# A change to a kernel

A Trainium2 kernel in Tile. Each change is traced through the code before it is run; then its result is given, and at the end why.

## The inputs

From the reference program:

~~~python
D_MODEL = 1024
BATCH = 1
SEQ = 512
DEPTH = 1
N_HEADS_ATTN = 8
HEAD_DIM = 64
V_DIM = 2 * HEAD_DIM
QK_WIDTH = N_HEADS_ATTN * 2 * HEAD_DIM
ATTN_WIDTH = N_HEADS_ATTN * V_DIM
Q_BLOCK = 128
N_BUCKETS = 32
MAX_DISTANCE = 128
CONV_WIDTH = D_MODEL
CONV_K = 3
IN_SPLITS = (QK_WIDTH, 2 * QK_WIDTH, 2 * QK_WIDTH + ATTN_WIDTH,
             2 * QK_WIDTH + ATTN_WIDTH + CONV_WIDTH,
             2 * QK_WIDTH + ATTN_WIDTH + 2 * CONV_WIDTH,
             2 * QK_WIDTH + ATTN_WIDTH + 3 * CONV_WIDTH,
             2 * QK_WIDTH + ATTN_WIDTH + 3 * CONV_WIDTH + D_MODEL)
IN_COLS = 2 * QK_WIDTH + ATTN_WIDTH + 3 * CONV_WIDTH + 2 * D_MODEL
N_GROUPS = 4
EXPERTS_PER_GROUP = 8
N_EXPERTS = N_GROUPS * EXPERTS_PER_GROUP
TOP_K_IN_GROUP = 2
D_EXPERT = 512
EXPERT_BLOCK = 128
LN_EPS = 1e-5
DN_ALPHA = (2 * DEPTH) ** 0.25
DN_BETA = (8 * DEPTH) ** -0.25
kernel_name = "hybrid_diffattn_shortconv_hmoe_deepnorm"
_drawn_inputs = setup_inputs
def setup_inputs(seed: int = 0) -> dict:
    key = jax.random.key(seed)
    ks = jax.random.split(key, 24)
    def nrm(k, shape, scale):
        return jax.random.normal(k, shape, jnp.float32) * scale
    L, D = DEPTH, D_MODEL
    return {
        "x": nrm(ks[0], (BATCH, SEQ, D), 1.0),
        "ln0_g": 1.0 + nrm(ks[1], (D,), 0.02),
        "ln0_b": nrm(ks[2], (D,), 0.02),
        "rel_table": nrm(ks[3], (N_BUCKETS, N_HEADS_ATTN), 0.5),
        "w_in": nrm(ks[4], (L, D, IN_COLS), D ** -0.5),
        "gate_b": nrm(ks[5], (L, 2, D), 0.1),
        "lam_vecs": nrm(ks[6], (L, 4, HEAD_DIM), 0.1),
        "subln_g": 1.0 + nrm(ks[7], (L, V_DIM), 0.02),
        "w_attn_proj": nrm(ks[8], (L, ATTN_WIDTH, D), ATTN_WIDTH ** -0.5),
        "conv_w": nrm(ks[9], (L, CONV_K, CONV_WIDTH), CONV_K ** -0.5),
        "w_conv_proj": nrm(ks[10], (L, CONV_WIDTH, D), CONV_WIDTH ** -0.5),
        "w_out": nrm(ks[11], (L, D, D), D ** -0.5 * DN_BETA),
        "ln1_g": 1.0 + nrm(ks[12], (L, D), 0.02),
        "ln1_b": nrm(ks[13], (L, D), 0.02),
        "w_rg": nrm(ks[14], (L, D, N_GROUPS), D ** -0.5),
        "b_rg": nrm(ks[15], (L, N_GROUPS), 0.01),
        "w_re": nrm(ks[16], (L, D, N_EXPERTS), D ** -0.5),
        "b_re": nrm(ks[17], (L, N_EXPERTS), 0.01),
        "w1": nrm(ks[18], (L, N_EXPERTS, D, D_EXPERT), D ** -0.5),
        "w3": nrm(ks[19], (L, N_EXPERTS, D, D_EXPERT), D ** -0.5),
        "w2": nrm(ks[20], (L, N_EXPERTS, D_EXPERT, D), D_EXPERT ** -0.5 * DN_BETA),
        "ln2_g": 1.0 + nrm(ks[21], (L, D), 0.02),
        "ln2_b": nrm(ks[22], (L, D), 0.02),
    }
def setup_inputs(seed=0):
    import zlib
    import numpy as np
    out = dict(_drawn_inputs(seed))
    spreads = {}
    factors = {'gate_b': 3.258,
     'subln_g': 8.0,
     'b_rg': 192.974,
     'b_re': 21.298,
     'ln2_g': 20.432,
     'ln2_b': 21.196}
    for name, (base, spread) in spreads.items():
        noise = np.random.default_rng([zlib.crc32(name.encode()), seed]).standard_normal(out[name].shape)
        drawn = base * np.exp(spread * noise) if base else spread * noise
        out[name] = __import__('jax').numpy.asarray(drawn.astype(out[name].dtype))
    for name, factor in factors.items():
        out[name] = (out[name] * factor).astype(out[name].dtype)
    return out
~~~

## The kernel

This version passes the check below. Parts that the changes do not touch are left out, as marked.

~~~python
import math
from contextlib import nullcontext
import concourse.bass as bass
from concourse import mybir
F32 = mybir.dt.float32
F32R = mybir.dt.float32r
I32 = mybir.dt.int32
AF = mybir.ActivationFunctionType
ALU = mybir.AluOpType
AX = mybir.AxisListType
PSUM = bass.MemoryType.PSUM
DRAM = bass.MemoryType.DRAM
ENG = mybir.EngineType
P = 128
S = 512
D = 1024
NT = S // P
ND = D // P
H = 8
HD = 64
EPS = 1e-5
SCALE = HD ** -0.5
LAM_INIT = 0.8 - 0.6 * math.exp(0.0)
ALPHA = 2.0 ** 0.25
QO, KO, VO, CBO, CCO, CXO, GAO, GCO = (i * 1024 for i in range(8))
MASKED = 1e30
NE = 32
DE = 512
def trunk(tc, a, out, dbg=None):
    nc = tc.nc
    V, A, T, G, SY = nc.vector, nc.scalar, nc.tensor, nc.gpsimd, nc.sync
    def dump(name, src):
        if dbg and name in dbg:
            SY.dma_start(dbg[name], src)
    pools = {}
    def open_pool(name, **kw):
        pools[name] = tc.tile_pool(name=name, **kw)
        return pools[name].__enter__()
    def close_pool(name):
        pools.pop(name).__exit__(None, None, None)
    def exp_tables():
        tc.keep_in_program_order(A.preload_act_table_set("natural_log_exp_and_others"))
# ... lines 43 to 46 left out
    wc = open_pool("wc", bufs=2, side="right", reuse_waits="tile")
    dr = open_pool("dr", bufs=1, space=DRAM)
    def rsqrt(pool, v, n, tag):
        y = pool.tile([P, n], F32, tag=tag + "y", name=tag + "y")
        t = pool.tile([P, n], F32, tag=tag + "t", name=tag + "t")
        A.activation(y[:], v, AF.Ln)
        first = A.activation(y[:], y[:], AF.Exp, scale=-0.5)
        V.tensor_tensor(t[:], v, y[:], op=ALU.mult)
        V.scalar_tensor_tensor(t[:], t[:], -0.5, y[:], op0=ALU.mult, op1=ALU.mult)
        V.scalar_tensor_tensor(y[:], t[:], 1.5, y[:], op0=ALU.add, op1=ALU.mult)
        return y, first
    def rsqrt_to(pool, y, v, tag):
        t = pool.tile([P, 1], F32, tag=tag + "t", name=tag + "t")
        A.activation(y, v, AF.Ln)
        A.activation(y, y, AF.Exp, scale=-0.5)
        V.tensor_tensor(t[:], v, y, op=ALU.mult)
        V.scalar_tensor_tensor(t[:], t[:], -0.5, y, op0=ALU.mult, op1=ALU.mult)
        V.scalar_tensor_tensor(y, t[:], 1.5, y, op0=ALU.add, op1=ALU.mult)
    pA = open_pool("pA", bufs=2, reuse_waits="tile")
    x_sb = big.tile([P, NT, D], F32, tag="big", name="x_sb")
    cpk = con.tile([P, 384], F32, name="cpk")
# ... lines 68 to 72 left out
    st = big.tile([P, 4096], F32, tag="big", name="st")
    ident = cpk[:, 0:128]
# ... lines 75 to 90 left out
    rel = con.tile([33, H], F32, name="rel")
# ... lines 92 to 95 left out
    wv = {n: a[n].rearrange("o (j p) n -> p (o j) n", p=P)
          for n in ("w_in", "w_attn_proj", "w_conv_proj", "w_out")}
    def parts_of(parts):
        return (slice(0, 4), slice(4, 8)) if parts is chunks[0] else (slice(0, 8),)
    def load(parts):
        raw = wc.tile([P, ND, 256], F32, tag="raw", name="raw")
        c = 0
        for n, c0, w in parts:
            for ks in parts_of(parts):
                SY.dma_start(raw[:, ks, c:c + w], wv[n][:, ks, c0:c0 + w])
            c += w
        return raw
    def split(raw, parts):
        wh = wc.tile([P, ND, 256], F32R, tag="wh", name="wh")
        wl = wc.tile([P, ND, 256], F32R, tag="wl", name="wl")
        for ks in parts_of(parts):
            A.copy(wh[:, ks], raw[:, ks])
            G.tensor_tensor(wl[:, ks], raw[:, ks], wh[:, ks].bitcast(F32), op=ALU.subtract)
        return wh, wl
    chunks = []
    for p2 in range(4):
        chunks.append([("w_in", VO + 256 * p2, 256)])
        for h in (2 * p2, 2 * p2 + 1):
            chunks.append([("w_in", QO + P * h, P), ("w_in", KO + P * h, P)])
            chunks.append([("w_in", CCO + P * h, P), ("w_in", CXO + P * h, P)])
        chunks.append([("w_in", CBO + 256 * p2, 256)])
    for j in range(8):
        chunks.append([("w_in", GAO + P * j, P), ("w_attn_proj", P * j, P)])
    for j in range(8):
        chunks.append([("w_in", GCO + P * j, P), ("w_conv_proj", P * j, P)])
    for c in range(4):
        chunks.append([("w_out", 256 * c, 256)])
    raws, splits = {}, {}
    state = {"next": 0}
    def chunk():
        i = state["next"]
        state["next"] += 1
        for k in (i, i + 1):
            if k < len(chunks) and k not in splits:
                if k not in raws:
                    raws[k] = load(chunks[k])
                if k == 1:
                    with tc.issue_after(shifted.ins):
                        splits[k] = split(raws[k], chunks[k])
                else:
                    splits[k] = split(raws[k], chunks[k])
        if i + 2 < len(chunks):
            raws[i + 2] = load(chunks[i + 2])
        return splits.pop(i)
    ps = open_pool("ps", bufs=2, space=PSUM)
    par = con.tile([P, 74], F32, name="par")
    def col(nm, i=0):
        return par[:, rowat[nm] + i:rowat[nm] + i + 1]
    stats0 = con.tile([P, NT, 3], F32, name="stats0")
    with tc.high_priority():
        for t in range(NT):
            bs = pA.tile([P, 2, 6], F32, tag="bs", name="bs")
# ... lines 153 to 155 left out
            V.bn_aggr(stats0[:, t, 0:2], bs[:])
            V.tensor_scalar(ve, ve, EPS, None, op0=ALU.add)
            rsqrt_to(pA, rs, ve, "l0")
            V.tensor_scalar(x_sb[:, t, :], x_sb[:, t, :], mu, rs, op0=ALU.subtract, op1=ALU.mult)
    pr = ps.tile([P, 512], F32, tag="tr", name="pr")
    T.transpose(pr[:, :73], rows[:73, :], ident[:73, :73])
    V.tensor_copy(par[:, :73], pr[:, :73])
    V.tensor_scalar(par[:, rowat["sg"]:rowat["sg"] + 1], par[:, rowat["sg"]:rowat["sg"] + 1],
                    1.0 - LAM_INIT, None, op0=ALU.mult)
    hTH = big.tile([P, ND, S], F32R, tag="big", name="hTH")
    hTL = big.tile([P, ND, S], F32R, tag="big", name="hTL")
    for j in range(ND):
        pt = ps.tile([P, 512], F32, tag="tr", name="pt")
        for t in range(NT):
            T.transpose(pt[:, t * P:(t + 1) * P], x_sb[:, t, j * P:(j + 1) * P], ident)
        h32 = pA.tile([P, S], F32, tag="e0", name="h32")
        shifted = A.activation(h32[:], pt[:], AF.Identity, bias=col("b0", j), scale=col("g0", j))
        V.tensor_copy(hTH[:, j, :], h32[:])
        turned = V.tensor_tensor(hTL[:, j, :], h32[:], hTH[:, j, :].bitcast(F32), op=ALU.subtract)
    pu = ps.tile([P, 512], F32, tag="s", name="pu", bufs=3)
    pu2 = ps.tile([P, 512], F32, tag="s", name="pu2", bufs=3)
    T.matmul(pu[:H, :512], rel[:], oh[:, 0:512], start=True, stop=True)
    T.matmul(pu2[:H, :128], rel[:], oh[:, 512:640], start=True, stop=True)
    u_sb = st[0:H, 1024:1664]
    with tc.issue_after(shifted.ins):
        A.copy(u_sb[:, 0:512], pu[:H, :512])
        A.copy(u_sb[:, 512:640], pu2[:H, :128])
    u_dr = dr.tile([H, 640], F32, name="u_dr")
    G.dma_start(u_dr[:], u_sb)
    lp = st[:, 1664:1792].rearrange("p (k d) -> p k d", k=2)
    ls = st[:, 1792:1794]
    nlam = con.tile([P, 1], F32, name="nlam")
    with tc.issue_after(turned.ins):
        V.tensor_tensor(lp, lv[:, 0:4:2, :], lv[:, 1:4:2, :], op=ALU.mult)
    V.tensor_reduce(ls, lp, axis=AX.X, op=ALU.add)
    A.activation(ls, ls, AF.Exp)
    V.tensor_tensor(nlam[:], ls[:, 1:2], ls[:, 0:1], op=ALU.subtract)
    V.tensor_scalar(nlam[:], nlam[:], LAM_INIT, None, op0=ALU.subtract)
    def dense(out_ps, w, c0, xh, xl, n=S):
        wh, wl = w
        for k in range(ND):
            for i, (l, r) in enumerate(((wh, xh), (wh, xl), (wl, xh))):
                T.matmul(out_ps, l[:, k, c0:c0 + P], r[:, k, :],
                         start=k == 0 and i == 0, stop=k == ND - 1 and i == 2)
    onTH = big.tile([P, H, S], F32R, tag="big", name="onTH")
    onTL = big.tile([P, H, S], F32R, tag="big", name="onTL")
    yTH = big.tile([P, ND, S], F32R, tag="big", name="yTH")
    yTL = big.tile([P, ND, S], F32R, tag="big", name="yTL")
    def values(p2):
        wh, wl = chunk()
        vH = pA.tile([P, NT, 2 * P], F32R, tag="vH", name="vH")
        vL = pA.tile([P, NT, 2 * P], F32R, tag="vL", name="vL")
        for t2 in range(2):
            pv = ps.tile([P, 2, 256], F32, tag="zd", name="pv")
            for tt in range(2):
                t = t2 * 2 + tt
                terms = [(k, l, r) for k in range(ND) for l, r in ((hTH, wh), (hTL, wh), (hTH, wl))]
                if p2 == 0:
                    terms.sort(key=lambda x: x[2] is wl)
                for i, (k, l, r) in enumerate(terms):
                    T.matmul(pv[:, tt, :], l[:, k, t * P:(t + 1) * P], r[:, k, :],
                             start=i == 0, stop=i == len(terms) - 1)
            hs = vH[:, 2 * t2:2 * t2 + 2, :]
            A.copy(hs, pv[:])
            V.tensor_tensor(vL[:, 2 * t2:2 * t2 + 2, :], pv[:], hs.bitcast(F32), op=ALU.subtract)
        return vH, vL
    def queries_keys(h):
        w = chunk()
        q0 = pA.tile([P, S], F32R, tag="q0", name="q0")
        q1 = pA.tile([P, S], F32R, tag="q1", name="q1")
        k0 = pA.tile([P, S], F32R, tag="k0", name="k0")
        k1 = pA.tile([P, S], F32R, tag="k1", name="k1")
        kl = pA.tile([P, S], F32R, tag="kl", name="kl")
        lo, hi = slice(0, 64), slice(64, 128)
        pq = ps.tile([P, S], F32, tag="zd", name="pq")
        dense(pq[:], w, 0, hTH, hTL)
        A.mul(q0[lo], pq[lo], -SCALE)
        A.mul(q1[hi], pq[hi], -SCALE)
        V.scalar_tensor_tensor(q0[hi], pq[lo], -SCALE, q0[lo].bitcast(F32), op0=ALU.mult, op1=ALU.subtract)
        V.scalar_tensor_tensor(q1[lo], pq[hi], -SCALE, q1[hi].bitcast(F32), op0=ALU.mult, op1=ALU.subtract)
        pk = ps.tile([P, S], F32, tag="zd", name="pk")
        dense(pk[:], w, P, hTH, hTL)
        A.copy(k0[lo], pk[lo])
        A.copy(k1[hi], pk[hi])
        A.copy(k0[hi], pk[lo])
        A.copy(k1[lo], pk[hi])
        V.tensor_tensor(kl[lo], pk[lo], k0[lo].bitcast(F32), op=ALU.subtract)
        V.tensor_tensor(kl[hi], pk[hi], k1[hi].bitcast(F32), op=ALU.subtract)
        return (q0, k0, 0), (q1, k1, 64), kl
    def attention(h, v, qk):
        vH, vL = v
        kl = qk[2]
        bt = pA.tile([P, S], F32, tag="bt", name="bt", bufs=1)
        src = u_dr[h:h + 1, 0:1]
        SY.dma_start(bt[:], bass.AP(tensor=src.tensor, offset=src.offset, ap=[[1, P], [1, S]]))
        po = ps.tile([P, NT, P], F32, tag="o", name="po", bufs=1)
        ss = pA.tile([P, NT], F32, tag="ss", name="ss")
        s1 = pA.tile([P, NT], F32, tag="s1", name="s1")
        for i in range(NT):
            w = (i + 1) * P
            pr, sums = [], []
            for s, (q, k, b0) in enumerate(qk[:2]):
                psc = ps.tile([P, S], F32, tag="s", name="psc", bufs=3)
                T.matmul(psc[:, :w], q[:, i * P:(i + 1) * P], k[:, :w], start=True, stop=False)
                T.matmul(psc[:, :w], q[b0:b0 + 64, i * P:(i + 1) * P], kl[b0:b0 + 64, :w],
                         start=False, stop=True)
                e = pA.tile([P, S], F32, tag=f"e{s}", name=f"e{s}")
                mn = pA.tile([P, 1], F32, tag=f"mn{s}", name=f"mn{s}")
                V.tensor_tensor_reduce(e[:, :w], psc[:, :w], bt[:, 0:w][:, ::-1], 1.0, 3e38,
                                       op0=ALU.add, op1=ALU.min, accum_out=mn[:])
                sm = s1[:, i:i + 1] if s == 0 else pA.tile([P, 1], F32, tag="s2", name="s2")[:]
                A.activation(e[:, :w], e[:, :w], AF.Exp, bias=mn[:], scale=-1.0, accum_out=sm)
                pr.append(e)
                sums.append(sm)
            c = pA.tile([P, 1], F32, tag="c", name="c")
            V.reciprocal(c[:], sums[1])
            V.scalar_tensor_tensor(c[:], c[:], nlam[:], sums[0], op0=ALU.mult, op1=ALU.mult)
            V.scalar_tensor_tensor(pr[0][:, :w], pr[1][:, :w], c[:], pr[0][:, :w], op0=ALU.mult, op1=ALU.add)
            pt = ps.tile([P, 512], F32, tag="tr", name="pt")
            for kt in range(i + 1):
                T.transpose(pt[:, kt * P:(kt + 1) * P], pr[0][:, kt * P:(kt + 1) * P], ident)
            ah = pA.tile([P, S], F32R, tag="ah", name="ah")
            al = pA.tile([P, S], F32R, tag="al", name="al")
            A.copy(ah[:, :w], pt[:, :w])
            V.tensor_tensor(al[:, :w], pt[:, :w], ah[:, :w].bitcast(F32), op=ALU.subtract)
            for kt in range(i + 1):
                ks, vs = slice(kt * P, (kt + 1) * P), slice(h % 2 * P, (h % 2 + 1) * P)
                for n, (l, r) in enumerate(((ah, vH), (al, vH), (ah, vL))):
                    T.matmul(po[:, i, :], l[:, ks], r[:, kt, vs],
                             start=kt == 0 and n == 0, stop=kt == i and n == 2)
            sq = pA.tile([P, P], F32, tag="sq", name="sq", bufs=1)
            A.activation(sq[:], po[:, i, :], AF.Square, accum_out=ss[:, i:i + 1])
        v = pA.tile([P, NT], F32, tag="v", name="v")
        V.scalar_tensor_tensor(v[:], s1[:], EPS, s1[:], op0=ALU.mult, op1=ALU.mult)
        V.scalar_tensor_tensor(v[:], ss[:], 1.0 / P, v[:], op0=ALU.mult, op1=ALU.add)
        f, _ = rsqrt(pA, v[:], NT, "rm")
        on = pA.tile([P, NT, P], F32, tag="e1", name="on")
        V.tensor_tensor(on[:], po[:], f[:].unsqueeze(2).to_broadcast([P, NT, P]), op=ALU.mult)
        pt = ps.tile([P, 512], F32, tag="tr", name="pt")
        for t in range(NT):
            T.transpose(pt[:, t * P:(t + 1) * P], on[:, t, :], ident)
        A.activation(onTH[:, h, :], pt[:], AF.Copy, scale=col("sg"))
        V.scalar_tensor_tensor(onTL[:, h, :], pt[:], col("sg"), onTH[:, h, :].bitcast(F32),
                               op0=ALU.mult, op1=ALU.subtract)
    def conv_in(w):
        pcc = ps.tile([P, S], F32, tag="zd", name="pcc")
        pcx = ps.tile([P, S], F32, tag="zd", name="pcx")
        dense(pcc[:], w, 0, hTH, hTL)
        dense(pcx[:], w, P, hTH, hTL)
        u = pA.tile([P, S + 2], F32, tag="u", name="u", bufs=1)
        A.copy(u[:, 2:], pcc[:])
        V.memset(u[:, 0:2], 0.0)
        V.tensor_tensor(u[:, 2:], pcx[:], u[:, 2:], op=ALU.mult)
        return u
    def conv(j, u):
        y = pA.tile([P, S], F32, tag="y", name="y")
        A.activation(y[:], u[:, 2:], AF.Copy, scale=col("cw", 16 + j))
        V.scalar_tensor_tensor(y[:], u[:, 1:S + 1], col("cw", 8 + j), y[:], op0=ALU.mult, op1=ALU.add)
        V.scalar_tensor_tensor(y[:], u[:, 0:S], col("cw", j), y[:], op0=ALU.mult, op1=ALU.add)
        return y
    for p2 in range(4):
        v = values(p2)
        ys = []
        for h in (2 * p2, 2 * p2 + 1):
            attention(h, v, queries_keys(h))
            ys.append(conv(h, conv_in(chunk())))
        w = chunk()
        for n, y in enumerate(ys):
            j = 2 * p2 + n
            pcb = ps.tile([P, S], F32, tag="zd", name="pcb")
            dense(pcb[:], w, n * P, hTH, hTL)
            V.tensor_tensor(y[:], pcb[:], y[:], op=ALU.mult)
            A.copy(yTH[:, j, :], y[:])
            V.tensor_tensor(yTL[:, j, :], y[:], yTH[:, j, :].bitcast(F32), op=ALU.subtract)
    if dbg:
        dump("onTH", onTH[:].bitcast(F32))
        dump("onTL", onTL[:].bitcast(F32))
        dump("hTH", hTH[:].bitcast(F32))
        dump("hTL", hTL[:].bitcast(F32))
# ... lines 335 to 341 left out
    g1 = pW.tile([P, 2, D], F32, name="g1")
# ... lines 343 to 345 left out
    wr = pC.tile([P, S], F32, tag="sg", name="wr")[:, 0:36 * ND].rearrange("p (j n) -> p j n", n=36)
    A.dma_start(wr[:, :, 0:4], a["w_rg"].rearrange("o (j p) n -> p (o j) n", p=P))
    A.dma_start(wr[:, :, 4:36], a["w_re"].rearrange("o (j p) n -> p (o j) n", p=P))
    gbT = con2.tile([P, 2, ND], F32, name="gbT")
    A.dma_start(gbT[:, 0, :], a["ln1_g"].rearrange("o (p j) -> p (o j)", p=P))
    A.dma_start(gbT[:, 1, :], a["ln1_b"].rearrange("o (p j) -> p (o j)", p=P))
    br = pW.tile([P, 36], F32, name="br")
    A.dma_start(br[:, 0:4], a["b_rg"].partition_broadcast(P))
    A.dma_start(br[:, 4:36], a["b_re"].partition_broadcast(P))
    trir = pW.tile([P, 2, P], F32R, name="trir")
    V.memset(trir[:, 1, :].bitcast(F32), 1.0)
    A.copy(trir[:, 0, :], cpk[:, P:2 * P])
    wg = pW.tile([P, ND, 36], F32, name="wg")
    wsum = pW.tile([P, 2, 36], F32, name="wsum")
# ... lines 360 to 363 left out
    cs = pW.tile([P, 2, 36], F32, name="cs")
    ps = open_pool("psB", bufs=2, space=PSUM, reuse_waits="tile")
    m1 = big2.tile([P, ND, S], F32, tag="big2", name="m1")
    hres = big2.tile([P, NT, D], F32, tag="big2", name="hres")
    for t in range(NT):
        A.dma_start(hres[:, t, :], xv[:, t, :])
    def gated(j, n, xh, xl):
        w = chunk()
        pg = ps.tile([P, S], F32, tag="z0", name="pg")
        po = ps.tile([P, S], F32, tag="z1", name="po")
        dense(pg[:], w, 0, hTH, hTL)
        dense(po[:], w, P, xh, xl)
        sg = pC.tile([P, S], F32, tag="sg", name="sg")
        A.activation(sg[:], pg[:], AF.Sigmoid, bias=col("gb", 8 * n + j))
        return sg, po
    for j in range(ND):
        sg, po = gated(j, 0, onTH, onTL)
        V.tensor_tensor(m1[:, j, :], po[:], sg[:], op=ALU.mult)
    pcs = ps.tile([P, 2, 36], F32, tag="cs", name="pcs", bufs=1)
# ... lines 383 to 385 left out
    mTs = [big.tile([P, 2, 2, ND, P], F32R, tag="big", name=f"mT{i}") for i in range(2)]
    gbc = pC.tile([P, 2, D], F32, tag="gbc", name="gbc", bufs=1)
# ... lines 388 to 390 left out
        sg, po = gated(j, 1, yTH, yTL)
# ... lines 392 to 416 left out
    def halves(tiles):
        return [t[:, 2048 * i:2048 * i + 2048] for t in tiles for i in range(2)]
    def chunk_ring(tags):
        return [wc.tile([P, 2048], F32, tag=g, name="ring" + g)[:] for g in tags]
    h1H = big.tile([P, NT, ND, P], F32R, tag="big", name="h1H")
    h1L = big.tile([P, NT, ND, P], F32R, tag="big", name="h1L")
    ring = halves([big.tile([P, 4096], F32, tag="big", name=f"ring{n}") for n in range(2)]
                  + [big2.tile([P, 4096], F32, tag="big2", name="ring4")])
    NRING = 15
    loaded = {"n": 1}
    def place(k):
        return ring[(k - 1) % NRING] if k else first[:]
    def load_one(k):
        SY.dma_start(place(k).rearrange("p (j f) -> p j f", j=wsrc[k].shape[1]), wsrc[k])
    def load_weights(upto):
        while loaded["n"] < min(upto, len(wsrc)):
            load_one(loaded["n"])
            loaded["n"] += 1
    def weights(n):
        h = [place(6 * n + i) for i in range(6)]
        up_ = [x.rearrange("p (j f) -> p j f", j=4) for x in h[:4]]
        dn_ = [x.rearrange("p (j f) -> p j f", j=2) for x in h[4:]]
        return ([up_[j // 4 * 2][:, j % 4, :] for j in range(ND)],
                [up_[j // 4 * 2 + 1][:, j % 4, :] for j in range(ND)],
                [dn_[j // 2][:, j % 2, :] for j in range(4)])
    pD = open_pool("pD", bufs=2, reuse_waits="tile")
    ps = open_pool("psE", bufs=1, space=PSUM, reuse_waits="tile")
# ... lines 444 to 446 left out
    def small(shape, nm, dt=F32):
        return pD.tile([P] + shape, dt, name=nm, bufs=1)
    def bc(ap, shape):
        return ap.to_broadcast([P] + shape)
# ... lines 451 to 453 left out
    rk = con2.tile([P, NT, NE], F32, name="rk")
    cnt = con2.tile([P, 4], I32, name="cnt")
    cntf = con2.tile([P, NE], F32, name="cntf")
    cmx = con2.tile([P, 1], I32, name="cmx")
    ghl = con2.tile([P, NT, NE, 2], F32R, name="ghl")
    def router(t, f):
        hrT = pD.tile([P, 4, P], F32, tag="hrT", name="hrT")
        pt = ps.tile([P, 512], F32, tag="c", name="pt", bufs=2)
# ... lines 462 to 467 left out
        def products():
            plg = ps.tile([P, 4, 64], F32, tag="h", name="plg")
            for jj in range(4):
                T.matmul(plg[:, 0, 0:36], hrT[:, jj, :], wg[:, 4 * f + jj, :], start=jj == 0, stop=jj == 3)
            return plg[:, 0, 0:36]
        return products
    def statistics(t):
        mv, sh = pD.tile([P, 2], F32, name=f"mv{t}", bufs=1), pD.tile([P, 1], F32, name=f"sh{t}", bufs=1)
        V.bn_aggr(mv[:], st1[:, t, :, :])
        ve = pD.tile([P, 1], F32, tag="ve", name="ve")
        V.tensor_scalar(ve[:], mv[:, 1:2], EPS, None, op0=ALU.add)
        rs, tiles[t]["exp"] = rsqrt(pD, ve[:], 1, f"l1{t}")
        V.scalar_tensor_tensor(sh[:], mv[:, 0:1], -1.0, rs[:], op0=ALU.mult, op1=ALU.mult)
        return mv, rs, sh
    def normed(t, rs, sh):
        ht = hres[:, t, :]
        A.activation(ht, ht, AF.Identity, bias=sh[:], scale=rs[:])
    def in_parts(t):
        hp = hres[:, t, :].rearrange("p (q j) -> p j q", j=ND)
        for hf in range(2):
            js = slice(4 * hf, 4 * hf + 4)
            A.copy(h1H[:, t, js, :], hp[:, js, :])
        for hf in range(2):
            js = slice(4 * hf, 4 * hf + 4)
            eng = V if (t, hf) == (3, 1) else G
            with tc.issue_after(tiles[3]["sel"].ins) if eng is V else nullcontext():
                low = eng.tensor_tensor(h1L[:, t, js, :], hp[:, js, :], h1H[:, t, js, :].bitcast(F32), op=ALU.subtract)
            if eng is G:
                tiles[t]["low"] = low
    def route(t, plg, mv, rs):
        lt, gt_, et = lg[:, t, :], lg[:, t, 0:4], lg[:, t, 4:36].rearrange("p (g k) -> p g k", g=4)
        gd, g1x = pD.tile([P, 4], F32, tag="gd", name="gd"), pD.tile([P, 1], F32, tag="g1x", name="g1x")
        em, s1 = pD.tile([P, 4, 8], F32, tag="em", name="em"), pD.tile([P, 8], F32, tag="s1", name="s1")
        V.scalar_tensor_tensor(lt, cs[:, 0, :], mv[:, 0:1], lg0[:, t, :], op0=ALU.mult, op1=ALU.add)
        V.tensor_tensor(lt, plg, lt, op=ALU.add)
# ... lines 503 to 514 left out
        V.scalar_tensor_tensor(asg[:, t, :].rearrange("p (g k) -> p g k", g=4), bc(cc[:, t, :].unsqueeze(1), [4, 8]),
                               c8[:, t, 1:2], gs, op0=ALU.is_ge, op1=ALU.mult)
    def gather_sel(rcols, iot, n, gt, t=slice(0, NT)):
        k = len(range(NT)[t])
        return V.tensor_tensor(gt[:, t, :n, :], bc(rcols[:, t].unsqueeze(3), [k, n, 64]),
                               bc(iot.unsqueeze(1).unsqueeze(1), [k, n, 64]), op=ALU.is_equal)
    def gather_part(gt, hf, n, px, t):
        for i, h in enumerate((h1H, h1L)):
            T.matmul(px[:64 * n], gt[:, t, :n, :], h[:, t, 4 * hf:4 * hf + 4, :],
                     start=t == 0 and i == 0, stop=t == NT - 1 and i == 1)
    def sel_tile():
        return con2.tile([P, NT, 2, 64], F32R, tag="gt", name="gt")
    def project(c, t, wh, wl, between=()):
        pd = ps.tile([P, 512], F32, tag="p1", name="pd", bufs=2)[:, 0:256]
        between = dict(between)
        for k in range(ND):
            for i, (l, r) in enumerate(((0, wh), (1, wh), (0, wl))):
                T.matmul(pd, mTs[t // 2][:, l, t % 2, k, :], r[:, k, :],
                         start=k == 0 and i == 0, stop=k == ND - 1 and i == 2)
            if k in between:
                between[k]()
        hs = hres[:, t, c * 256:(c + 1) * 256]
        V.scalar_tensor_tensor(hs, hs, ALPHA, pd, op0=ALU.mult, op1=ALU.add)
        V.bn_stats(st1[:, t, c, :], hs)
    for c in range(3):
        wh, wl = chunk()
# ... lines 541 to 547 left out
    wh, wl = chunk()
    ring += chunk_ring(("raw", "wh", "wl"))
    load_weights(11)
    tiles = [{} for _ in range(NT)]
    px0 = [ps.tile([P, 512], F32, tag="x", name="px", bufs=2) for _ in range(2)]
    prk = ps.tile([P, 512], F32, tag="p2", name="prk")[:, 0:3 * NE].rearrange("p (t e) -> p t e", t=3)
    gt0 = sel_tile()
    ge, gp, e2, ga = small([NT, 4], "ge"), small([NT], "gp"), small([NT], "e2"), small([NT, 2], "ga")
    def turned_(t):
        x = tiles[t]
        x["router"] = router(t, 1)
        x["stats"] = statistics(t)
        for n in ((0,), (1,), (), (2, 3))[t]:
            normed(n, *tiles[n]["stats"][1:])
            if n < NT - 1:
                in_parts(n)
    def routed(t):
        x = tiles[t]
        route(t, x["router"](), *x["stats"][:2])
    def before(t):
        out = prk[:, t, :] if t < 3 else ps.tile([P, 4, 64], F32, tag="h", name="prk3")[:, 0, 0:NE]
        for n in range(t):
            T.matmul(out, trir[:, 1, :], asg[:, n, :], start=n == 0, stop=False)
        return out
    def listed(t, out=None):
        out = before(t) if out is None else out
        T.matmul(out, trir[:, 0, :], asg[:, t, :], start=t == 0, stop=True)
        V.scalar_tensor_tensor(rk[:, t, :], out, 1.0, asg[:, t, :].bitcast(F32), op0=ALU.add, op1=ALU.mult)
        tiles[t]["sel"] = gather_sel(rk[:, :, 0:9:8], iota, 2, gt0, slice(t, t + 1))
    def warm(n, src):
        for _ in range(n):
            spare = ps.tile([P, 512], F32, tag="c", name="spare", bufs=2)
            T.matmul(spare[:], ident, src, start=True, stop=True)
    def gathered(t, hf):
        gather_part(gt0, hf, 2, px0[hf], t)
    with tc.manual_schedule(engines={ENG.PE, ENG.Activation}):
        project(3, 0, wh, wl)
        project(3, 1, wh, wl, {1: lambda: turned_(0), 6: lambda: routed(0)})
        ring += halves([big.tile([P, 4096], F32, tag="big", name="ring2")])
# ... lines 587 to 598 left out
        pcn = ps.tile([P, 512], F32, tag="p1", name="pcn", bufs=2)[:, 0:NE]
# ... lines 600 to 614 left out
    first = wc.tile([P, 2048], F32, tag="wl", name="first")
    load_one(0)
    ring += chunk_ring(("wh",)) + halves([big.tile([P, 4096], F32, tag="big", name="ring3")])
# ... lines 618 to 639 left out
        gate = small([NT, NE], "gate")
# ... lines 641 to 655 left out
    ysb = [None, pE.tile([P, 2, 512], F32R, name="ysb1", bufs=1)]
    sels = [None, pE.tile([P, S], F32R, name="sel1", bufs=1)]
    selc = pE.tile([P, S], F32R, name="selc", bufs=1)
    xg = pE.tile([P, 2, 512], F32, tag="xg", name="xg", bufs=1)
    xT0 = pE.tile([P, ND, P], F32, name="xT0", bufs=1)
    ysb[0] = pE.tile([P, 2, 512], F32R, name="ysb0", bufs=1)
    sels[0] = pE.tile([P, S], F32R, name="sel0", bufs=1)
    acc = hres
    slot = cpk[:, 320:321]
    identr = con2.tile([NE, NE], F32R, name="identr")
    V.tensor_copy(identr[:], cpk[:NE, :NE])
    def gather_out(px, hf, n, xg, apart=True):
        (V.tensor_copy if hf and apart else A.copy)(xg[:64 * n, hf, :], px[:64 * n])
    def gather_turn(xg, n, xT):
        m = 64 * n
        for hf in range(2):
            px = ps.tile([P, 4, P], F32, tag="x", name="px", bufs=2)
# ... lines 673 to 682 left out
    def up(*blocks):
        outs = [ps.tile([P, DE], F32, tag=b[5], name="p1", bufs=2) for b in blocks]
        for j in range(ND):
            for p1, (few, xT, s0, w1, w3, _) in zip(outs, blocks):
                n = 4 if few else 2
                m, wd = P // n, 2 * DE // n
                for g in range(n):
                    c0 = g * wd % DE
                    T.matmul(p1[m * g:m * g + m, 0:wd], xT[:, j, s0:s0 + m], (w1, w3)[2 * g // n][j][:, c0:c0 + wd],
                             start=j == 0, stop=j == ND - 1)
        return outs
    turns = {"n": 0}
    def act(p1, n):
        hh = first[0:64, 1024:1536]
        A.activation(hh[:, :n], p1[0:64, :n], AF.Silu)
        V.tensor_tensor(hh[:, :n], p1[64:128, :n], hh[:, :n], op=ALU.mult)
        return hh
    def turn(hh, n):
        ph = ps.tile([P, 4, 64], F32, tag="h", name="ph")
        turns["n"] += 1
        c0 = 1536 + 256 * (turns["n"] % 2)
        hT = first[:, c0:c0 + 256].rearrange("p (j q) -> p j q", j=4)
        for jj in range(n):
            T.transpose(ph[:, jj, :], hh[:, jj * P:(jj + 1) * P], ident[:64, :64])
        A.copy(hT[:, :n, :], ph[:, :n, :])
        return hT
    def down(hT, w2, y0, y1, gc, tag="p2", bufs=1):
        p2 = ps.tile([P, 512], F32, tag=tag, name="p2", bufs=bufs)
        for j in range(4):
            T.matmul(p2[0:64], hT[:, j, :], w2[j][:, 0:512], start=j == 0, stop=j == 3)
            T.matmul(p2[64:128], hT[:, j, :], w2[j][:, 512:1024], start=j == 0, stop=j == 3)
        parts = ((y0, slice(0, 64), slice(64, 128)), (y1, slice(64, 128), slice(0, 64)))
        for y, h, l in parts:
            A.activation(y[h], p2[h], AF.Copy, scale=gc)
        for y, h, l in parts:
            V.scalar_tensor_tensor(y[l], p2[h], gc, y[h].bitcast(F32), op0=ALU.mult, op1=ALU.subtract)
    def down32(hT, w2, y0, y1, gc, tag="p2", bufs=1, at=((0, 64), (64, 0))):
        p2 = ps.tile([P, 512], F32, tag=tag, name="p2", bufs=bufs)
# ... lines 721 to 724 left out
        parts = []
# ... lines 726 to 733 left out
    rT = con2.tile([NE, S], F32R, name="rT")
    def spread_sel(lhs, slt, sel):
        pb = ps.tile([P, S], F32, tag="c", name="pb", bufs=2)
        T.matmul(pb[:], lhs, rT[:], start=True, stop=True)
        V.tensor_scalar(sel[:], pb[:], slt, None, op0=ALU.is_equal)
    def spread(parts):
        for hf in range(2):
            for t in range(NT):
                pc = ps.tile([P, 512], F32, tag="cx"[t % 2], name="pc", bufs=2)
                for i, (sel, ys) in enumerate(parts):
                    T.matmul(pc[:], sel[:, t * P:(t + 1) * P], ys[hf], start=i == 0, stop=i == len(parts) - 1)
                at = acc[:, t, hf * 512:(hf + 1) * 512]
                V.tensor_tensor(at, pc[:], at, op=ALU.add)
    def row_of(e):
        return bc2(identr[:, e:e + 1], [NE, P])
    def bc2(ap, shape):
        return ap.to_broadcast(shape)
    iota2 = con2.tile([P, 64], F32, name="iota2")
    slot2 = con2.tile([P, 1], F32, name="slot2")
    V.tensor_scalar(iota2[:], iota, 64.0, None, op0=ALU.add)
    V.tensor_scalar(slot2[:], slot, 64.0, None, op0=ALU.add)
    slot3 = con2.tile([P, 1], F32, name="slot3")
    V.tensor_scalar(slot3[:], cpk[:, 321:322], 64.0, None, op0=ALU.add)
    def gate_cols(gt, n, gcols, gc):
        pg = ps.tile([P, 4, 64], F32, tag="h", name="pg")
        for t in range(NT):
            T.matmul(pg[:64 * n, 0, 0:2 * n], gt[:, t, :n, :], gcols[:, t, :, :], start=t == 0, stop=t == NT - 1)
        for i in range(n):
            rows_ = slice(64 * i, 64 * i + 64)
            V.tensor_reduce(gc[rows_], pg[rows_, 0, 2 * i:2 * i + 2], axis=AX.X, op=ALU.add)
    def gather(rcols, gcols, iot, n, xT, gc):
        gt = sel_tile()
        gather_sel(rcols, iot, n, gt)
        xg = pE.tile([P, 2, 512], F32, tag="xg", name="xg", bufs=1)
        for hf in range(2):
            px = ps.tile([P, 512], F32, tag="x", name="px", bufs=2)
            for t in range(NT):
                gather_part(gt, hf, n, px, t)
            gather_out(px, hf, n, xg)
        gate_cols(gt, n, gcols, gc)
        gather_turn(xg, n, xT)
    class block:
        def __init__(self, few, rcols, gcols, iot, slt, lhs, w1, w3, w2, xT):
            self.few, self.w2, self.slt, self.lhs = few, w2, slt, lhs
            self.gc = pE.tile([64, 1], F32, tag="gcw", name="gcw")
            gather(rcols, gcols, iot, 1, xT, self.gc)
            self.up = (few, xT, 0, w1, w3, "x")
        def down(self, p1):
            hh = act(p1, 256 if self.few else DE)
            self.sel = selc
            spread_sel(self.lhs, self.slt, self.sel)
            hT = turn(hh, 2 if self.few else 4)
            self.ys = ys = pE.tile([P, 2, 512], F32R, tag="xg", name="yc", bufs=1)
            if self.few:
                down32(hT, self.w2, ys[:, 0], ys[:, 1], self.gc[:], tag="x", bufs=2, at=((0, 32), (0, 32)))
            else:
                down(hT, self.w2, ys[:, 0], ys[:, 1], self.gc[:], tag="x", bufs=2)
        def add(self):
            k = 64 if self.few else P
            spread([(self.sel[0:k], [self.ys[0:k, 0], self.ys[0:k, 1]])])
    def pair(q, xT, gc):
        es = slice(order[2 * q], order[2 * q] + 9, 8)
        gather(rk[:, :, es], ghl[:, :, es, :], iota, 2, xT, gc)
    def expert(m, e, few, sel, ys, xT, gc, done, nxt, crowd=None):
        w1, w3, w2 = weights(m)
        more = crowd() if crowd is not None else None
# ... lines 800 to 821 left out
    gcs = [pE.tile([P, 1], F32, name=f"gc{i}", bufs=1) for i in range(2)]
    with tc.manual_schedule(engines={ENG.PE}):
# ... lines 824 to 827 left out
        prt = ps.tile([P, 512], F32, tag="c", name="prt", bufs=2)
# ... lines 829 to 834 left out
        for _ in range(2):
            seen = ps.tile([P, DE], F32, tag="p1", name="seen", bufs=2)
# ... lines 837 to 850 left out
        def arm(few, more=None):
            loaded["n"] = had
            crowd = None
            if more is not None:
                def crowd():
                    return block(more, rk[:, :, e:e + 1], ghl[:, :, e:e + 1, :], iota2[:],
                                 (slot3 if more else slot2)[:], row_of(e), *weights(m),
                                 spare)
            expert(m, e, few, sels[n], yss[n], *cur, done, nxt, crowd)
            load_weights(6 * m + 6 + NRING)
# ... lines 861 to 872 left out
    with tc.If(most > 128):
        e1 = pE.tile([P, 1], F32, name="e1", bufs=1)
        V.memset(e1[:], 1.0)
        with tc.For_i(0, NE, 1) as i:
            pick = pE.tile([P, NE], F32, name="pick", bufs=1)
            tmp = first[:, 1024:1024 + NT * NE].rearrange("p (t e) -> p t e", t=NT)
            re, ge_ = pE.tile([P, NT, 1], F32, name="re", bufs=1), pE.tile([P, NT, 1, 2], F32R, name="ge_", bufs=1)
            gef = pE.tile([P, NT, 2], F32, name="gef", bufs=1)
            ce, ci = pE.tile([P, 1], F32, name="ce", bufs=1), pE.tile([P, 1], I32, name="ci", bufs=1)
            lhs = pE.tile([NE, P], F32R, name="lhs", bufs=1)
# ... lines 883 to 894 left out
            with tc.If(n_i > 128):
# ... lines 896 to 901 left out
                iob, slb = pE.tile([P, 64], F32, name="iob", bufs=1), pE.tile([P, 1], F32, name="slb", bufs=1)
# ... lines 903 to 914 left out
    sq = place(6 * NE + 1)
    eps2 = pE.tile([P, 1], F32, name="eps2", bufs=1)
    V.memset(eps2[:], EPS / ALPHA ** 2)
    last = pE.tile([1, 1], F32, name="last", bufs=1)
    A.copy(last[:], yss[1][1][0:1, 0:1].bitcast(F32))
    exp_tables()
    sm, nmu, ve, y, u = (pE.tile([P, NT, 2], F32, name=n, bufs=1) for n in ("sm", "nmu", "ve", "y2", "u2"))
    for t in range(NT):
        for hf in range(2):
            pc = ps.tile([P, 512], F32, tag="cx"[hf], name="pc", bufs=2)
# ... lines 925 to 927 left out
        summed = V.tensor_scalar(nmu[:, t, 0:1], sm[:, t, 0:1], sm[:, t, 1:2], -1.0 / D, op0=ALU.add, op1=ALU.mult)
    for t in range(NT):
        at = acc[:, t, :]
        mt, vt, yt, ut = (x[:, t, 0:1] for x in (nmu, ve, y, u))
        A.activation(sq[:, 1024 * (t % 2):1024 * (t % 2) + 1024], at, AF.Square, bias=mt, accum_out=vt)
        A.activation(yt, vt, AF.Ln, scale=1.0 / D, bias=eps2[:])
        A.activation(yt, yt, AF.Exp, scale=-0.5)
# ... lines 935 to 949 left out
_INS = ["x", "ln0_g", "ln0_b", "rel_table", "w_in", "gate_b", "lam_vecs", "subln_g", "w_attn_proj", "conv_w",
        "w_conv_proj", "w_out", "ln1_g", "ln1_b", "w_rg", "b_rg", "w_re", "b_re", "w1", "w3", "w2", "ln2_g", "ln2_b"]
_OUT = ((1, S, D), "float32")
def kernel(**inputs):
# ... lines 954 to 961 left out
    for n, v in given.items():
        arrays[f"in_{n}_dram"] = v
        args[n] = nc.dram_tensor(f"in_{n}_dram", v.shape, mybir.dt.from_np(v.dtype), kind="ExternalInput").ap()
    out = nc.dram_tensor("out_dram", _OUT[0], mybir.dt.from_np(_np.dtype(_OUT[1])), kind="ExternalOutput").ap()
# ... lines 966 to 969 left out
def bucket_const():
    import numpy as np
    n = np.arange(512)
    nf = np.maximum(n, 1).astype(np.float32)
    large = 16 + (np.log(nf / 16) / math.log(128 / 16) * 16).astype(np.int32)
    b = np.where(n < 16, n, np.minimum(large, 31))
    m = np.zeros((33, 640), np.float32)
    for x in range(512):
        m[b[511 - x], 638 - x] = -1.0
    m[32, :127] = MASKED
    return m
def pack_const():
    import numpy as np
    m = np.zeros((128, 384), np.float32)
    m[:, 0:128] = np.eye(128)
    m[:, 128:256] = np.triu(np.ones((128, 128)), 1)
    m[:, 256:320] = np.arange(64)[None, :] + 1
    m[:, 328:336] = np.arange(8, 0, -1)
    m[:, 336:368] = 4 ** (np.arange(32) % 8)[None, :]
    m[:, 368:376] = np.arange(8, 0, -1) / 16
    m[:, 320] = np.arange(128) % 64 + 1
    m[:, 321] = np.arange(128) % 32 + 1
    return m
~~~

## The check

Each version is built for the chip and then run in the instruction-level simulator with its race detector on. The run must end, and the outputs must be finite and agree with the reference within bounds. A version can fail by a data race, a semaphore race, a deadlock, NaN or inf, wrong values, a read of memory that it has not written, or a refusal by the build. The simulator fills memory that was never written with NaN and refuses most reads of bytes that still belong to an earlier tile. Tile gives a tile its slot at its first write; tiles of one tag take their slots in the order in which the code first writes them, while other ready work may be reordered; a deadlock over slots is found when the kernel is built.

## Change 1, to the kernel above

~~~diff
--- before.py
+++ after.py
@@ -108,17 +108,21 @@
     def split(raw, parts):
         wh = wc.tile([P, ND, 256], F32R, tag="wh", name="wh")
         wl = wc.tile([P, ND, 256], F32R, tag="wl", name="wl")
-        for ks in parts_of(parts):
+        for ks in (slice(0, 4), slice(4, 8)):
             A.copy(wh[:, ks], raw[:, ks])
             G.tensor_tensor(wl[:, ks], raw[:, ks], wh[:, ks].bitcast(F32), op=ALU.subtract)
         return wh, wl
     chunks = []
-    for p2 in range(4):
-        chunks.append([("w_in", VO + 256 * p2, 256)])
-        for h in (2 * p2, 2 * p2 + 1):
-            chunks.append([("w_in", QO + P * h, P), ("w_in", KO + P * h, P)])
-            chunks.append([("w_in", CCO + P * h, P), ("w_in", CXO + P * h, P)])
-        chunks.append([("w_in", CBO + 256 * p2, 256)])
+    stream = ["V0"]
+    for p2 in range(3):
+        stream += [f"Q{2 * p2}", f"C{2 * p2}", f"V{p2 + 1}", f"Q{2 * p2 + 1}", f"C{2 * p2 + 1}", f"B{p2}"]
+    stream.remove("B2")
+    stream += ["Q6", "Q7", "B2", "C6", "C7", "B3"]
+    for what in stream:
+        n = int(what[1])
+        chunks.append({"V": [("w_in", VO + 256 * n, 256)], "B": [("w_in", CBO + 256 * n, 256)],
+                       "Q": [("w_in", QO + P * n, P), ("w_in", KO + P * n, P)],
+                       "C": [("w_in", CCO + P * n, P), ("w_in", CXO + P * n, P)]}[what[0]])
     for j in range(8):
         chunks.append([("w_in", GAO + P * j, P), ("w_attn_proj", P * j, P)])
     for j in range(8):
@@ -157,7 +161,7 @@
             V.tensor_scalar(ve, ve, EPS, None, op0=ALU.add)
             rsqrt_to(pA, rs, ve, "l0")
             V.tensor_scalar(x_sb[:, t, :], x_sb[:, t, :], mu, rs, op0=ALU.subtract, op1=ALU.mult)
-    pr = ps.tile([P, 512], F32, tag="tr", name="pr")
+    pr = ps.tile([P, 512], F32, tag="tr", name="pr", bufs=2)
     T.transpose(pr[:, :73], rows[:73, :], ident[:73, :73])
     V.tensor_copy(par[:, :73], pr[:, :73])
     V.tensor_scalar(par[:, rowat["sg"]:rowat["sg"] + 1], par[:, rowat["sg"]:rowat["sg"] + 1],
@@ -165,15 +169,15 @@
     hTH = big.tile([P, ND, S], F32R, tag="big", name="hTH")
     hTL = big.tile([P, ND, S], F32R, tag="big", name="hTL")
     for j in range(ND):
-        pt = ps.tile([P, 512], F32, tag="tr", name="pt")
+        pt = ps.tile([P, 512], F32, tag="tr", name="pt", bufs=2)
         for t in range(NT):
             T.transpose(pt[:, t * P:(t + 1) * P], x_sb[:, t, j * P:(j + 1) * P], ident)
         h32 = pA.tile([P, S], F32, tag="e0", name="h32")
         shifted = A.activation(h32[:], pt[:], AF.Identity, bias=col("b0", j), scale=col("g0", j))
         V.tensor_copy(hTH[:, j, :], h32[:])
         turned = V.tensor_tensor(hTL[:, j, :], h32[:], hTH[:, j, :].bitcast(F32), op=ALU.subtract)
-    pu = ps.tile([P, 512], F32, tag="s", name="pu", bufs=3)
-    pu2 = ps.tile([P, 512], F32, tag="s", name="pu2", bufs=3)
+    pu = ps.tile([P, 512], F32, tag="s", name="pu", bufs=2)
+    pu2 = ps.tile([P, 512], F32, tag="s", name="pu2", bufs=2)
     T.matmul(pu[:H, :512], rel[:], oh[:, 0:512], start=True, stop=True)
     T.matmul(pu2[:H, :128], rel[:], oh[:, 512:640], start=True, stop=True)
     u_sb = st[0:H, 1024:1664]
@@ -191,20 +195,28 @@
     A.activation(ls, ls, AF.Exp)
     V.tensor_tensor(nlam[:], ls[:, 1:2], ls[:, 0:1], op=ALU.subtract)
     V.tensor_scalar(nlam[:], nlam[:], LAM_INIT, None, op0=ALU.subtract)
+    clock = {"now": 0, "due": []}
+    def step(n=1):
+        clock["now"] += n
+        while clock["due"] and clock["due"][0][0] <= clock["now"]:
+            clock["due"].pop(0)[1]()
+    def later(n, fn):
+        clock["due"].append((clock["now"] + n, fn))
+        clock["due"].sort(key=lambda x: x[0])
     def dense(out_ps, w, c0, xh, xl, n=S):
         wh, wl = w
         for k in range(ND):
             for i, (l, r) in enumerate(((wh, xh), (wh, xl), (wl, xh))):
                 T.matmul(out_ps, l[:, k, c0:c0 + P], r[:, k, :],
                          start=k == 0 and i == 0, stop=k == ND - 1 and i == 2)
+            step()
     onTH = big.tile([P, H, S], F32R, tag="big", name="onTH")
     onTL = big.tile([P, H, S], F32R, tag="big", name="onTL")
     yTH = big.tile([P, ND, S], F32R, tag="big", name="yTH")
     yTL = big.tile([P, ND, S], F32R, tag="big", name="yTL")
     def values(p2):
         wh, wl = chunk()
-        vH = pA.tile([P, NT, 2 * P], F32R, tag="vH", name="vH")
-        vL = pA.tile([P, NT, 2 * P], F32R, tag="vL", name="vL")
+        v = pA.tile([P, NT, 2, 2, P], F32R, tag="v", name="v")
         for t2 in range(2):
             pv = ps.tile([P, 2, 256], F32, tag="zd", name="pv")
             for tt in range(2):
@@ -215,10 +227,13 @@
                 for i, (k, l, r) in enumerate(terms):
                     T.matmul(pv[:, tt, :], l[:, k, t * P:(t + 1) * P], r[:, k, :],
                              start=i == 0, stop=i == len(terms) - 1)
-            hs = vH[:, 2 * t2:2 * t2 + 2, :]
-            A.copy(hs, pv[:])
-            V.tensor_tensor(vL[:, 2 * t2:2 * t2 + 2, :], pv[:], hs.bitcast(F32), op=ALU.subtract)
-        return vH, vL
+                    if i % 6 == 5:
+                        step()
+            pq = pv[:].rearrange("p t (h d) -> p t h d", h=2)
+            hs, ls = (v[:, 2 * t2:2 * t2 + 2, :, n, :] for n in range(2))
+            A.copy(hs, pq)
+            V.tensor_tensor(ls, pq, hs.bitcast(F32), op=ALU.subtract)
+        return v
     def queries_keys(h):
         w = chunk()
         q0 = pA.tile([P, S], F32R, tag="q0", name="q0")
@@ -242,20 +257,21 @@
         V.tensor_tensor(kl[lo], pk[lo], k0[lo].bitcast(F32), op=ALU.subtract)
         V.tensor_tensor(kl[hi], pk[hi], k1[hi].bitcast(F32), op=ALU.subtract)
         return (q0, k0, 0), (q1, k1, 64), kl
-    def attention(h, v, qk):
-        vH, vL = v
+    def attention(h, v, qk, when=(4, 9)):
         kl = qk[2]
         bt = pA.tile([P, S], F32, tag="bt", name="bt", bufs=1)
         src = u_dr[h:h + 1, 0:1]
         SY.dma_start(bt[:], bass.AP(tensor=src.tensor, offset=src.offset, ap=[[1, P], [1, S]]))
-        po = ps.tile([P, NT, P], F32, tag="o", name="po", bufs=1)
+        po = ps.tile([P, NT, 2, P], F32, tag="o", name="po", bufs=1)
         ss = pA.tile([P, NT], F32, tag="ss", name="ss")
         s1 = pA.tile([P, NT], F32, tag="s1", name="s1")
-        for i in range(NT):
-            w = (i + 1) * P
+        w_of = [(i + 1) * P for i in range(NT)]
+        probs, parts = {}, {}
+        def scored(i):
+            w = w_of[i]
             pr, sums = [], []
             for s, (q, k, b0) in enumerate(qk[:2]):
-                psc = ps.tile([P, S], F32, tag="s", name="psc", bufs=3)
+                psc = ps.tile([P, S], F32, tag="s", name="psc", bufs=2)
                 T.matmul(psc[:, :w], q[:, i * P:(i + 1) * P], k[:, :w], start=True, stop=False)
                 T.matmul(psc[:, :w], q[b0:b0 + 64, i * P:(i + 1) * P], kl[b0:b0 + 64, :w],
                          start=False, stop=True)
@@ -271,32 +287,47 @@
             V.reciprocal(c[:], sums[1])
             V.scalar_tensor_tensor(c[:], c[:], nlam[:], sums[0], op0=ALU.mult, op1=ALU.mult)
             V.scalar_tensor_tensor(pr[0][:, :w], pr[1][:, :w], c[:], pr[0][:, :w], op0=ALU.mult, op1=ALU.add)
-            pt = ps.tile([P, 512], F32, tag="tr", name="pt")
+            probs[i] = pr[0]
+        def turned(i):
+            w, pr = w_of[i], probs[i]
+            pt = ps.tile([P, 512], F32, tag="tr", name="pt", bufs=2)
             for kt in range(i + 1):
-                T.transpose(pt[:, kt * P:(kt + 1) * P], pr[0][:, kt * P:(kt + 1) * P], ident)
+                T.transpose(pt[:, kt * P:(kt + 1) * P], pr[:, kt * P:(kt + 1) * P], ident)
             ah = pA.tile([P, S], F32R, tag="ah", name="ah")
             al = pA.tile([P, S], F32R, tag="al", name="al")
             A.copy(ah[:, :w], pt[:, :w])
             V.tensor_tensor(al[:, :w], pt[:, :w], ah[:, :w].bitcast(F32), op=ALU.subtract)
+            parts[i] = ah, al
+        def summed(i):
+            ah, al = parts[i]
             for kt in range(i + 1):
-                ks, vs = slice(kt * P, (kt + 1) * P), slice(h % 2 * P, (h % 2 + 1) * P)
-                for n, (l, r) in enumerate(((ah, vH), (al, vH), (ah, vL))):
-                    T.matmul(po[:, i, :], l[:, ks], r[:, kt, vs],
-                             start=kt == 0 and n == 0, stop=kt == i and n == 2)
+                ks = slice(kt * P, (kt + 1) * P)
+                T.matmul(po[:, i, :, :], ah[:, ks], v[:, kt, h % 2, :, :], start=kt == 0, stop=False)
+                T.matmul(po[:, i, 1, :], al[:, ks], v[:, kt, h % 2, 0, :], start=False, stop=kt == i)
             sq = pA.tile([P, P], F32, tag="sq", name="sq", bufs=1)
-            A.activation(sq[:], po[:, i, :], AF.Square, accum_out=ss[:, i:i + 1])
-        v = pA.tile([P, NT], F32, tag="v", name="v")
-        V.scalar_tensor_tensor(v[:], s1[:], EPS, s1[:], op0=ALU.mult, op1=ALU.mult)
-        V.scalar_tensor_tensor(v[:], ss[:], 1.0 / P, v[:], op0=ALU.mult, op1=ALU.add)
-        f, _ = rsqrt(pA, v[:], NT, "rm")
-        on = pA.tile([P, NT, P], F32, tag="e1", name="on")
-        V.tensor_tensor(on[:], po[:], f[:].unsqueeze(2).to_broadcast([P, NT, P]), op=ALU.mult)
-        pt = ps.tile([P, 512], F32, tag="tr", name="pt")
-        for t in range(NT):
-            T.transpose(pt[:, t * P:(t + 1) * P], on[:, t, :], ident)
-        A.activation(onTH[:, h, :], pt[:], AF.Copy, scale=col("sg"))
-        V.scalar_tensor_tensor(onTL[:, h, :], pt[:], col("sg"), onTH[:, h, :].bitcast(F32),
-                               op0=ALU.mult, op1=ALU.subtract)
+            A.copy(sq[:], po[:, i, 1, :])
+            V.tensor_tensor(po[:, i, 0, :], po[:, i, 0, :], sq[:], op=ALU.add)
+            A.activation(sq[:], po[:, i, 0, :], AF.Square, accum_out=ss[:, i:i + 1])
+        def normed():
+            ms = pA.tile([P, NT], F32, tag="ms", name="ms")
+            V.scalar_tensor_tensor(ms[:], s1[:], EPS, s1[:], op0=ALU.mult, op1=ALU.mult)
+            V.scalar_tensor_tensor(ms[:], ss[:], 1.0 / P, ms[:], op0=ALU.mult, op1=ALU.add)
+            f, _ = rsqrt(pA, ms[:], NT, "rm")
+            on = pA.tile([P, NT, P], F32, tag="e1", name="on")
+            V.tensor_tensor(on[:], po[:, :, 0, :], f[:].unsqueeze(2).to_broadcast([P, NT, P]), op=ALU.mult)
+            pt = ps.tile([P, 512], F32, tag="tr", name="pt", bufs=2)
+            for t in range(NT):
+                T.transpose(pt[:, t * P:(t + 1) * P], on[:, t, :], ident)
+            A.activation(onTH[:, h, :], pt[:], AF.Copy, scale=col("sg"))
+            V.scalar_tensor_tensor(onTL[:, h, :], pt[:], col("sg"), onTH[:, h, :].bitcast(F32),
+                                   op0=ALU.mult, op1=ALU.subtract)
+        first, apart = when
+        for i in range(NT):
+            at = first + apart * i
+            later(at, lambda i=i: scored(i))
+            later(at + 8, lambda i=i: turned(i))
+            later(at + 12, lambda i=i: summed(i))
+        later(first + 3 * apart + 24, normed)
     def conv_in(w):
         pcc = ps.tile([P, S], F32, tag="zd", name="pcc")
         pcx = ps.tile([P, S], F32, tag="zd", name="pcx")
@@ -313,20 +344,28 @@
         V.scalar_tensor_tensor(y[:], u[:, 1:S + 1], col("cw", 8 + j), y[:], op0=ALU.mult, op1=ALU.add)
         V.scalar_tensor_tensor(y[:], u[:, 0:S], col("cw", j), y[:], op0=ALU.mult, op1=ALU.add)
         return y
-    for p2 in range(4):
-        v = values(p2)
-        ys = []
-        for h in (2 * p2, 2 * p2 + 1):
-            attention(h, v, queries_keys(h))
-            ys.append(conv(h, conv_in(chunk())))
+    def gate(n, y):
         w = chunk()
-        for n, y in enumerate(ys):
-            j = 2 * p2 + n
+        for i in range(2):
+            j = 2 * n + i
             pcb = ps.tile([P, S], F32, tag="zd", name="pcb")
-            dense(pcb[:], w, n * P, hTH, hTL)
-            V.tensor_tensor(y[:], pcb[:], y[:], op=ALU.mult)
-            A.copy(yTH[:, j, :], y[:])
-            V.tensor_tensor(yTL[:, j, :], y[:], yTH[:, j, :].bitcast(F32), op=ALU.subtract)
+            dense(pcb[:], w, i * P, hTH, hTL)
+            V.tensor_tensor(y[j][:], pcb[:], y[j][:], op=ALU.mult)
+            A.copy(yTH[:, j, :], y[j][:])
+            V.tensor_tensor(yTL[:, j, :], y[j][:], yTH[:, j, :].bitcast(F32), op=ALU.subtract)
+    vs, ys = {}, {}
+    with tc.manual_schedule(engines={ENG.PE}):
+        for what in stream:
+            n = int(what[1])
+            if what[0] == "V":
+                vs[n] = values(n)
+            elif what[0] == "Q":
+                attention(n, vs[n // 2], queries_keys(n), {6: (10, 9), 7: (30, 6)}.get(n, (8, 9)))
+            elif what[0] == "C":
+                ys[n] = conv(n, conv_in(chunk()))
+            else:
+                gate(n, ys)
+        step(1000)
     if dbg:
         dump("onTH", onTH[:].bitcast(F32))
         dump("onTL", onTL[:].bitcast(F32))
~~~

### Trace

**Step 1. The hunks.**
- `split`: always two halves, `slice(0, 4)` and `slice(4, 8)`, on tags `wh`, `wl`.
- `chunks`: the first 24 are reordered by `stream`.
- Tag `tr`: explicit `bufs=2`. Tag `s`: `bufs` 3 → 2.
- `step`/`later`: a trace-time clock; `dense` steps once per `k`.
- `values`: one tile `v` `[P, NT, 2, 2, P]`, tag `v`, replaces `vH`, `vL`; it steps at `i % 6 == 5`.
- `attention`: `po` becomes `[P, NT, 2, P]`; the body is deferred as `scored`, `turned`, `summed`, `normed`; the statistic moves to tag `ms`.
- Main loop: driven by `stream` under `manual_schedule` on PE, closed by `step(1000)`.

**Step 2. Stream and clock.** After `remove("B2")` the stream is V0 Q0 C0 V1 Q1 C1 B0 Q2 C2 V2 Q3 C3 B1 Q4 C4 V3 Q5 C5 Q6 Q7 B2 C6 C7 B3: 24 entries, one `chunk()` each, in the order of `chunks`. `dense` gives 8 steps and runs twice for Q, C and B. `values` gives 24/6 = 4 steps × 4 token tiles. Entry m therefore ends at clock 16(m+1). `attention` is called at the end of its Q: heads 0–7 at 32, 80, 128, 176, 224, 272, 304, 320.

**Step 3. Events.** With `(8, 9)`, relative to the call: `scored` 8, 17, 26, 35; `turned` 16, 25, 34, 43; `summed` 20, 29, 38, 47; `normed` 8+27+24 = 59.
- Head 0: `scored` 40–67, `normed` 91. Head 1: `scored(0)` 88, `turned(0)` 96, `summed(0)` 100.
- Head 5: `scored` 280, 289, 298, 307; `summed(3)` 319; `normed` 331.
- Head 6, `(10, 9)`: `scored` 314, 323, 332, 341; `turned` 322, 331, 340, 349; `summed` 326, 335, 344, 353; `normed` 304+61 = 365.
- Head 7, `(30, 6)`: `scored` 350, 356, 362, 368; `turned` 358…376; `summed` 362, 368, 374, 380; `normed` 392, run by `step(1000)`.

**Step 4. PSUM space.** `tr` 2 banks, `s` 2, `zd` 2, `o` 4×2×128×4 = 4096 bytes = 2 banks. The sum is 8 of 8, as before (2+3+2+1). It fits.

**Step 5. Accumulation in `po`.** Tile i takes 1024 bytes, so i = 0, 1 share a bank and i = 2, 3 the other. The Trainium skill, "PSUM — Partial Sum Buffer", states that a first matmul clears written-bits over the bank but not data. Does `summed(1)` damage tile 0? Group 0 is finished and never accumulated again, and the data stays. Inside a group, `start=kt == 0` writes all 256 columns and sets their bits, so `po[:, i, 1, :]` adds `al·vH` onto `ah·vL`. Then `sq` copies half 1 and the add gives `ah·vH + ah·vL + al·vH` in half 0, the three original terms. `V.tensor_tensor(po[:, i, 0, :], po[:, i, 0, :], sq[:])` has one PSUM input and an fp32 PSUM output, both legal. The matmul with `stop` writes only half 1; the same page says the last flag has no hardware effect.

**Step 6. Layout of `v`.** `pq` is `p t h d`, and `hs = v[:, 2*t2:2*t2+2, :, 0, :]` has shape `[P, 2, 2, 128]`. `v[:, kt, h % 2, :, :]` is 256 contiguous elements, high then low. Both `t2` trips write all of it before any read. Size is 8 KiB × 2, equal to `vH` plus `vL`. V2 writes from clock 152 into v0's slot, last read at head 1's `summed(3)`, 127. V3 writes from 248, v1 last read at 223. Both are free.

**Step 7. Tag `o`, one slot, heads 0–4.** The slot frees after `V.tensor_tensor(on[:], po[:, :, 0, :], ...)` in `normed`. Head 0's `normed` is at 91 and head 1's first write at 100. The same 9-step margin holds up to head 4 → 5 (283, 292).

**Step 8. Tag `o`, head 5 → 6.** Head 6's `summed(0)` is traced at 326 and head 5's `normed` at 331. The first matmul into po6 waits for po5's release, which needs the `on` multiply of head 5. That multiply is a VectorE instruction; PE's fixed order does not hold it directly. Does it depend on PE work behind 326?
- `ms`, `f`: need `s1`, `ss` of head 5, complete by 319.
- `on` has tag `e1`, two slots. First writes in code order: e1(h5,3) at 307, e1(h6,0) at 314, e1(h6,1) at 323, on5 at 331. on5 needs e1(h6,0) released. Its last reader is the `scalar_tensor_tensor` in `scored(0)`, fed by matmuls at 314, ahead of 326. e1(h6,1) is fed by matmuls at 323, also ahead.

With VectorE and ScalarE free to reorder, this crossing can resolve: the blocked `A.copy(sq[:], ...)` of 326 is not ready and later work may pass it.

**Step 9. Tag `o`, head 6 → 7.** Head 7's `summed(0)` is traced at 320+30+12 = 362; head 6's `normed` at 365. At 362 two events tie. `later` appended `summed(0)` before `scored(2)` and the sort is stable, so `summed(0)` is traced first. PE order: `summed7(0)` matmuls, then the `psc` matmuls of `scored7(2)`.
- `summed7(0)` is po7's first write and needs po6 released, so it needs `V.tensor_tensor(on[:], po[:, :, 0, :], ...)` of head 6.
- That instruction is on6's first write, tag `e1`. Code order of `e1` first writes: (h7,0) 350, (h7,1) 356, (h7,2) 362, on6 365. Tiles of one tag are first written in code order, so on6 follows e1(h7,2).
- e1(h7,2) is first written by `V.tensor_tensor_reduce(e[:, :w], psc[:, :w], ...)`, which reads the `psc` of `scored7(2)`.
- Those matmuls sit behind `summed7(0)` on PE. The Trainium skill, "TensorE: Matmul & The Clock Gate", states that matmuls start and end in program order, and `manual_schedule` keeps the traced order.

The chain closes on itself: `summed7(0)` → on6 → e1(h7,2) → `psc` matmul → `summed7(0)`.

**Step 10. Remaining tags.**
- `y`, two slots: y4 (240) and y5 (288) are freed by B2 (≤336) before C6 writes at 352.
- `q0`…`kl`: Q7 writes from 312 into head 5's slots, last read at 307.
- `bt`, one slot: bt6 loads after 307, bt7 after 341; first reads are at 314 and 350.
- `e0`: `scored(i+2)` always follows `turned(i)`; head 7 has 362 after 358.
- `ah`/`al`: `turned7(2)` at 370 follows `summed7(0)`.
- `zd`: deferred events between a `dense` and its evacuation take no `zd` slot.
- `split` in halves reads `raw`, fully loaded by `load`.

None adds an earlier fault. The definition of pool `big` is among the lines left out and its use is unchanged.

**Step 11. Weighing.** Space, operands, layout and arithmetic hold. The crossing at head 5 → 6 can be resolved by reordering, and would be a deadlock as well if it were not. The crossing at head 6 → 7 is a slot cycle through the single `o` slot, the write order of `e1` and the fixed PE order, independent of timing. It rests on `manual_schedule` fixing PE order, as its name and use indicate. The forecast is a deadlock over slots, found at build.

Verdict before the run: it deadlocks (chance of passing: 10 in 100).

### Result

The version deadlocked.

~~~text
DeadlockException: Deadlock detected!
Tile wh_3287 (needed by I-3289, InstTensorCopy from kernel.py::112) is waiting for a slot of tag 'wh' (without tag= or offset=, a tile's tag is its name) of pool 'wc' (bufs=2); all of that tag's slots are held by wh_2974, wh_3105.
Tile raw_3462 (needed by I-3463, InstDMACopy from kernel.py::105) is waiting for a slot of tag 'raw' (without tag= or offset=, a tile's tag is its name) of pool 'wc' (bufs=2); all of that tag's slots are held by raw_3111, raw_3293.
Tile po_2822 (needed by I-3183, InstMatmult from kernel.py::305) is waiting for a slot of tag 'o' of pool 'ps' (bufs=1); all of that tag's slots are held by po_2666.
If the tiles on a line above must be live at the same time, raise bufs= for their tag or give some of them another tag.
  line 1005, in kernel: with _tile.TileContext(nc) as tc:
~~~

## Trying a fix

Step 9 found this fault. The ids between the chunk loads place po_2822 at head 7 and its holder po_2666 at head 6; I-3183 is `summed7(0)`. The waits on wh_3287 and raw_3462 follow. The repair must trace `summed7(0)` after head 6's `normed`, at 365.

~~~diff
--- before.py
+++ after.py
@@ -361,5 +361,5 @@
                 vs[n] = values(n)
             elif what[0] == "Q":
-                attention(n, vs[n // 2], queries_keys(n), {6: (10, 9), 7: (30, 6)}.get(n, (8, 9)))
+                attention(n, vs[n // 2], queries_keys(n), {6: (10, 9), 7: (34, 6)}.get(n, (8, 9)))
             elif what[0] == "C":
                 ys[n] = conv(n, conv_in(chunk()))
~~~

Head 7 now scores at 354, 360, 366 and 372, and `summed(0)` falls at 366, behind `normed` of head 6 at 365. The multiply into `on` then precedes the third `e1` of head 7 and needs only matmuls up to 360. Slots are unchanged, and the last `summed` lands at 384. Head 5 to 6 still crosses, but the message shows head 6 holding `o`. A hidden numeric or race fault remains the risk. Chance of passing: 85 in 100.

The patched version passed the check.

The patched version passes, so the build resolves the order once `summed(0)` of head 7 is traced after `normed` of head 6; it was not run on a chip. The patch cures the fault for the check. It moves all of head 7's deferred work four clock steps later, so that `summed(0)` of head 7 is traced one step behind `normed` of head 6 (366 against 365). That the repair must do so is too strict: by the chain of step 9, tracing the `psc` matmuls of head 7's `scored(2)` ahead of `summed(0)` would also break the cycle. Heads 5 and 6 still cross (326 against 331), a place to mend if orders change. The ids alone place the message's tiles only by inference; the patch moves nothing but head 7's events, and its pass bears the placing out.

## Why change 1 failed

With one slot for `o`, the next head's first `summed` matmul may stand ahead of the `on` multiply only if that multiply needs no matmul behind it. The check's rule on tiles of one tag puts `on` behind each earlier `e1` tile, and `manual_schedule` fixes the PE order. Before the change, `attention` traced the `on` multiply before the next head's first `po` write.

The build yields no kernel.

On a chip. The build stops while the instructions are being ordered, so no program exists and nothing reaches a chip.

The trace in hindsight. Step 9 decided it and holds: the tie at 362, the write order of `e1` and the fixed PE order.

Steps 9 and 11 took the meaning of `manual_schedule` from its name; the deadlock, and its removal by tracing head 7's work four steps later, agree with that reading. Step 8 left the crossing of heads 5 and 6 (326 against 331) resting on VectorE and ScalarE work being reordered. The patched version keeps that crossing unchanged and passes, so the build resolves it. Its pass also bears out the PSUM total of step 4, in the build, and the accumulation of step 5, in the simulator only. Step 10 rested on the left-out definition of pool `big`.

To carry over. When deferred work is traced into a fixed PE order and a tile is first written before the last read of the tile whose slot it takes is traced, follow that last read through its inputs, the release of the slot it writes into and the earlier first writes of that tag, ties included. None of these may need a PE instruction queued behind the waiting one.
